# A change to a kernel

A Trainium2 kernel in raw Bass. Each change is traced through the code before it is run; then its result is given, and at the end why.

## The inputs

From the reference program:

~~~python
D_MODEL = 1024
BATCH = 1
SEQ = 1024
DEPTH = 1
DEC_BATCH = 8
DEC_SEQ = 1
PAST_LEN = 256
PAGE_SIZE = 128
N_META = 16
N_HEADS_A = 4
DH_QK = 64
DV_A = 2 * DH_QK
W_A = N_HEADS_A * DV_A
QK_W = N_HEADS_A * 2 * DH_QK
W_C = D_MODEL - W_A
CONV_WIDTH = 3
D_MIX = W_A + W_C
D_PROJ = 2 * QK_W + W_A + 3 * W_C
SPLITS = [QK_W, 2 * QK_W, 2 * QK_W + W_A, 2 * QK_W + W_A + W_C, 2 * QK_W + W_A + 2 * W_C]
N_BUCKETS = 32
MAX_EXACT = N_BUCKETS // 2
MAX_DISTANCE = 128
N_GROUPS = 4
EXPERTS_PER_GROUP = 8
N_EXPERTS = N_GROUPS * EXPERTS_PER_GROUP
TOP_K = 2
D_FF = 256
Q_BLOCK = 128
EPS = 1e-5
NEG_INF = -1e30
ATTN_SCALE = DH_QK ** -0.5
kernel_name = "hymba_diffattn_shortconv_hiermoe_step"
_drawn_inputs = setup_inputs
def setup_inputs(seed: int = 0) -> dict:
    key = jax.random.key(seed)
    ks = jax.random.split(key, 32)
    f32 = jnp.float32
    n_pages = PAST_LEN // PAGE_SIZE
    n_pool = (DEC_BATCH * n_pages * 5) // 4
    nrm = lambda kk, shape, scale=1.0: jax.random.normal(kk, shape, f32) * scale
    gain = lambda kk, shape: 1.0 + 0.02 * jax.random.normal(kk, shape, f32)
    page_table = jax.random.permutation(ks[5], n_pool)[:DEC_BATCH * n_pages]
    page_table = page_table.reshape(DEC_BATCH, n_pages).astype(jnp.int32)
    return {
        "x_prompt": nrm(ks[0], (BATCH, SEQ, D_MODEL)),
        "x_sample": nrm(ks[1], (DEC_BATCH, DEC_SEQ, D_MODEL)),
        "cache_k": nrm(ks[2], (DEPTH, n_pool, PAGE_SIZE, N_HEADS_A, 2, DH_QK)),
        "cache_v": nrm(ks[3], (DEPTH, n_pool, PAGE_SIZE, N_HEADS_A, DV_A)),
        "state_conv": nrm(ks[4], (DEPTH, DEC_BATCH, CONV_WIDTH - 1, W_C)),
        "page_table": page_table,
        "meta_tokens": nrm(ks[6], (N_META, D_MODEL)),
        "rel_bias": nrm(ks[7], (N_BUCKETS, N_HEADS_A), 0.5),
        "w_in": nrm(ks[8], (DEPTH, D_MODEL, D_PROJ), D_MODEL ** -0.5),
        "w_out": nrm(ks[9], (DEPTH, D_MIX, D_MODEL), D_MIX ** -0.5),
        "norm_attn": gain(ks[10], (DEPTH, D_MODEL)),
        "norm_ffn": gain(ks[11], (DEPTH, D_MODEL)),
        "lambda_q1": nrm(ks[12], (DEPTH, DH_QK), 0.1),
        "lambda_k1": nrm(ks[13], (DEPTH, DH_QK), 0.1),
        "lambda_q2": nrm(ks[14], (DEPTH, DH_QK), 0.1),
        "lambda_k2": nrm(ks[15], (DEPTH, DH_QK), 0.1),
        "attn_subln": gain(ks[16], (DEPTH, DV_A)),
        "conv_w": nrm(ks[17], (DEPTH, CONV_WIDTH, W_C), CONV_WIDTH ** -0.5),
        "conv_norm": gain(ks[18], (DEPTH, W_C)),
        "router_group": nrm(ks[19], (DEPTH, D_MODEL, N_GROUPS), D_MODEL ** -0.5),
        "router_expert": nrm(ks[20], (DEPTH, D_MODEL, N_EXPERTS), D_MODEL ** -0.5),
        "w_gate": nrm(ks[21], (DEPTH, N_EXPERTS, D_MODEL, D_FF), D_MODEL ** -0.5),
        "w_up": nrm(ks[22], (DEPTH, N_EXPERTS, D_MODEL, D_FF), D_MODEL ** -0.5),
        "w_down": nrm(ks[23], (DEPTH, N_EXPERTS, D_FF, D_MODEL), D_FF ** -0.5),
        "norm_final": gain(ks[24], (D_MODEL,)),
    }
def setup_inputs(seed=0):
    import zlib
    import numpy as np
    out = dict(_drawn_inputs(seed))
    spreads = {}
    factors = {'attn_subln': 3.165,
     'norm_final': 8.15,
     'norm_ffn': 3.5,
     'lambda_q2': 5.648,
     'conv_norm': 5.926}
    for name, (base, spread) in spreads.items():
        noise = np.random.default_rng([zlib.crc32(name.encode()), seed]).standard_normal(out[name].shape)
        drawn = base * np.exp(spread * noise) if base else spread * noise
        out[name] = __import__('jax').numpy.asarray(drawn.astype(out[name].dtype))
    for name, factor in factors.items():
        out[name] = (out[name] * factor).astype(out[name].dtype)
    return out
~~~

## The kernel

This version passes the check below. Parts that the changes do not touch are left out, as marked.

~~~python
from contextlib import ExitStack
import math
import numpy as np
import concourse.bass as bass
from concourse import mybir
F32 = mybir.dt.float32
F32R = mybir.dt.float32r
I32 = mybir.dt.int32
ALU = mybir.AluOpType
ACT = mybir.ActivationFunctionType
AX = mybir.AxisListType
P = 128
D = 1024
SEQ, META, DEC = 1024, 16, 8
TOK = META + SEQ + DEC
PROMPT = META + SEQ
NT = -(-TOK // P)
# ... lines 18 to 26 left out
NE, NG, EPG = 32, 4, 8
# ... lines 28 to 35 left out
CB = 96
OV = -(-TOK // CB) - 1
XB = 22
MAXB = NE + XB
# ... lines 40 to 48 left out
    cols, at = [], {}
    def put(name, a):
        a = np.broadcast_to(np.asarray(a, np.float32), (P, np.shape(a)[-1]))
        at[name] = (sum(c.shape[1] for c in cols), a.shape[1])
# ... lines 53 to 76 left out
def step_kernel(nc, I, O):
# ... lines 78 to 89 left out
    with ctx:
        cursor = [nc.sbuf_base + (-nc.sbuf_base) % 64]
        def at(name, shape, dt, offset):
            return nc.alloc_sbuf_tensor_at(name, shape, dt, offset=offset)
# ... lines 94 to 98 left out
        def keep(name, shape, dt=F32):
            size = 4 * int(np.prod(shape[1:]))
            return at(name, shape, dt, region(size))
# ... lines 102 to 105 left out
        cst = keep("cst", [P, NCST])
        NFIRST = P + 4 * NT
        def C(name, rows=P):
            a, n = CAT[name]
            return cst[0:rows, a:a + n]
        ssq = keep("ssq", [P, NT])
        rstd = keep("rstd", [P, NT])
        lamw = keep("lamw", [P, 8])
        rel33 = keep("rel33", [NE + 1, H])
        conv_w = keep("conv_w_T", [P, CJ, 3])
        conv_g = keep("conv_g_T", [P, CJ])
        subln = keep("subln", [P, P])
        cssq = keep("cssq", [P, NT])
        crstd = keep("crstd", [P, NT])
        mean_eps = keep("mean_eps", [P, NT])
        stT = keep("stT", [P, CJ, 2 * DEC])
        utail = keep("utail", [P, CJ, 10])
        logits = keep("logits", [P, NT, NG + NE])
        o_keys = region(512)
        s_keys = at("s_keys", [P, PAGES, DEC * H * 2], F32, o_keys)
        pages_sb = keep("pages_sb", [1, DEC * PAGES], I32)
# ... lines 127 to 129 left out
        ust = keep("ust", [P, UB, 20])
        hst = keep("hst", [P, 2, 4])
        gate_w = keep("gate_w", [P, 2, NT])
        addr = keep("addr", [P, 2 * NT], I32)
        slot_tok = keep("slot_tok", [P, MAXB], I32)
        xlist = keep("xlist", [P, XB + 1], I32)
        idx_cur = keep("idx_cur", [P, 4], I32)
        fst = keep("fst", [P, 4, 4])
# ... lines 138 to 144 stand in the diff
        TB = 4 * TOK + 32
        n_hi = at("n_hi", [P, KC, TOK], F32R, r0)
        n_lo = at("n_lo", [P, KC, TOK], F32R, r0 + 33536)
        r_w = r0 + 67072
        r_p = [r0 + 83456, r0 + 96448]
        r_vc = r0 + 109440
        r_kt = r0 + 113664
        r_st = r0 + 118272
        r_sc = r0 + 127488
        r_at = r0 + 144128
        r_on = r0 + 148736
        r_o = r0 + 149760
        r_c = r0 + 166528
        r_cv = r0 + 183296
# ... lines 159 to 172 left out
        o_n = at("o_n", [P, 2, P], F32, r_on)
# ... lines 174 to 206 left out
        pj = [bank(f"pj{i}") for i in range(6)]
# ... lines 208 to 221 left out
            def did(ins):
                ins.then_inc(s, 1)
                n[0] = n[0] + 1
                return n[0]
# ... lines 226 to 238 left out
        s_step = sem("s_step")
# ... lines 240 to 349 left out
        ROW_TILES = [(0, 4), (4, 8), (8, 9)]
# ... lines 351 to 427 left out
        def store_rows(sp, kind, h):
# ... lines 429 to 431 left out
            part = slice(P * h, P * (h + 1))
# ... lines 433 to 435 left out
            sp.dma_start(rows[0:P * (NT - 1), part].rearrange("(i p) c -> p i c", p=P), src[:, 0:NT - 1, :]).then_inc(s, 16)
            sp.dma_start(rows[P * (NT - 1):PROMPT, part], src[0:TAIL, NT - 1, :]).then_inc(s, 16)
            sp.dma_start(samp[:, part], src[TAIL:TAIL + DEC, NT - 1, :]).then_inc(s, 16)
# ... lines 439 to 571 left out
        def low_w(eng, n):
            eng.wait_ge(s_whi, n + 1)
            w = w_slot(n)
            eng.tensor_tensor(w_lo[w][:], w_raw[w][:], w_hi[w][:].bitcast(F32), ALU.subtract).then_inc(s_wlo, 1)
        def dve_low_wo(dve, m):
            hi, lo = (wc_hi, wc_lo) if m < 4 else (wa_hi, wa_lo)
            dve.wait_ge(s_whi, NB + m + 1)
            dve.tensor_tensor(lo[:, m % 4, :], wo_raw[m][:], hi[:, m % 4, :].bitcast(F32), ALU.subtract).then_inc(s_wol, 1)
# ... lines 580 to 590 left out
        def pool_split(pool, i, what):
# ... lines 592 to 596 left out
            pool.tensor_tensor(lo[:, i % 2, :, 0:M], src[:, :, cols(i)], hi[:, i % 2, :, 0:M].bitcast(F32), ALU.subtract).then_inc(s_csl, 1)
        def pool_ad(pool, did):
            pool.memset(c_ssum[:], 0.0).then_inc(s_cadd, 1)
            pool.wait_ge(s_first, 16)
            for i in range(NT):
# ... lines 602 to 605 left out
                pool.tensor_tensor(rstd[0:M, i:i + 1], mean_eps[0:M, i:i + 1], C("mhalf", M)[:, 0:1], ALU.pow).then_inc(s_rstd, 1)
            pool.wait_ge(s_wlo, 3)
            low_w(pool, 3)
            for s in range(SLOTS):
# ... lines 610 to 620 left out
                if s == S_CSUM + 1:
# ... lines 622 to 625 left out
                    pool.tensor_tensor(crstd[:], mean_eps[:], C("mhalf")[:, 0:NT], ALU.pow).then_inc(s_crstd, 1)
                if (i := tile_at(s, L_H)) is not None:
# ... lines 628 to 631 left out
                    pool.tensor_tensor(hst[0:M, i % 2, 2:3], hst[0:M, i % 2, 1:2], C("mhalf", M)[:, 0:1], ALU.pow).then_inc(s_hrstd, 1)
# ... lines 633 to 649 left out
        def act_evac(act, g):
# ... lines 651 to 654 left out
            part = slice(t0, t0 + tn)
            act.wait_ge(s_ch, g + 1)
            if kind == "V":
                act.activation(v_cur[:, part], src, ACT.Copy).then_inc(s_eva, 1)
            elif kind == "K":
                act.activation(kT[h % 2][:, part], src, ACT.Copy).then_inc(s_eva, 1)
            elif kind == "Q":
                act.activation(qT[h % 2][:, part], src, ACT.Copy, scale=DH ** -0.5).then_inc(s_eva, 1)
            else:
                if h >= 1 and c == 0:
                    act.wait_ge(s_cadd, h + 1)
                act.activation(hcv[:, part], src, ACT.Copy).then_inc(s_eva, 1)
# ... lines 667 to 674 left out
        def act_rows(act, kind, h):
# ... lines 676 to 680 left out
            for q, (t0, t1) in enumerate(ROW_TILES):
                M = P if t0 < 8 else LAST
                b = used_bank(act, kind, h, q)
                act.activation(dst[0:M, t0:t1, :], b[0:M, 0:P * (t1 - t0)].rearrange("p (t c) -> p t c", c=P), ACT.Copy).then_inc(s_be, 1)
# ... lines 685 to 699 left out
        def act_ad(act):
# ... lines 701 to 725 left out
            for c in range(3):
                a, b = 512 * c, min(GW, 512 * c + 512)
                act.wait_ge(s_bias, c + 1)
                act.activation(g_sb[:, a:b], pj[2 + c][0:H, 0:b - a], ACT.Copy).then_inc(s_gsb, 1)
# ... lines 730 to 732 left out
            act.activation(lamw[:, 2:4], lamw[:, 0:2], ACT.Exp).then_inc(s_lexp, 1)
            act.wait_ge(s_stT, 1)
            act.activation(stT[:].rearrange("p j s -> p (j s)"), pj[5][:, 0:CJ * 2 * DEC], ACT.Copy).then_inc(s_stT, 1)
# ... lines 736 to 740 left out
            for s in range(SLOTS):
# ... lines 742 to 802 left out
                if (t := unit_at(s, 1)) is not None:
# ... lines 804 to 808 left out
                    act.activation(junk_o[0:M, :], pj[4 + t % 2][0:M, 0:P], ACT.Square, accum_out=ust[0:M, t % UB, 15:16]).then_inc(s_osq, 1)
# ... lines 810 to 874 left out
        def pe_row_group(pe, kind, h, q):
# ... lines 876 to 879 left out
            t0, t1 = ROW_TILES[q]
# ... lines 881 to 884 left out
        def pe_flip(pe, h, q):
            pe.wait_ge(s_strin, 16 * (h + 1))
            b = use_bank(pe, "f", h, q)
            pe.matmul(b[:, 0:384], C("flip"), st_raw[:, 384 * q:384 * (q + 1)], start=True, stop=True).then_inc(s_b, 1)
# ... lines 889 to 946 left out
        def pe_ad(pe):
# ... lines 948 to 958 left out
            for c in range(3):
                a, b = 512 * c, min(GW, 512 * c + 512)
                pe.matmul(pj[2 + c][0:H, 0:b - a], rel33[:], hot_sb[:, a:b], start=True, stop=True).then_inc(s_bias, 1)
# ... lines 962 to 1084 left out
        def dve_conv(dve, did, h):
            def settle():
                dve.wait_ge(s_step, did.n[0])
# ... lines 1088 to 1098 left out
        def dve_combine(dve, did, t):
            def settle():
                dve.wait_ge(s_step, did.n[0])
# ... lines 1102 to 1111 left out
        def dve_scores(dve, did, s):
# ... lines 1113 to 1130 left out
            dve.wait_ge(s_step, did.n[0])
            dve.tensor_scalar(ust[0:M, x, 8:10], ust[0:M, x, 6:8], -1.0, None, ALU.mult).then_inc(s_nmx, 1)
        def dve_on(dve, t):
# ... lines 1134 to 1138 left out
            dve.scalar_tensor_tensor(o_n[0:M, t % 2, :], pj[4 + t % 2][0:M, 0:P], ust[0:M, x, 19:20], subln[0:M, :], ALU.mult, ALU.mult).then_inc(s_on, 1)
        def dve_ad(dve, did):
            did(dve.memset(rel33[NE:NE + 1, :], -BIG))
            did(dve.memset(u_ext[:, 0:2], 0.0))
            dve.wait_ge(s_step, did.n[0])
# ... lines 1144 to 1153 left out
            for i in range(NT):
# ... lines 1155 to 1157 left out
                for b in range(2):
                    dve.wait_ge(s_nhi, 2 * i + b + 1)
                    dve.tensor_tensor(n_lo[:, 4 * b:4 * b + 4, cols(i)], tp[b][:].rearrange("p (c t) -> p c t", c=4)[:, :, 0:M],
                                      n_hi[:, 4 * b:4 * b + 4, cols(i)].bitcast(F32), ALU.subtract).then_inc(s_nlo, 1)
# ... lines 1162 to 1167 left out
            dve.wait_ge(s_step, did.n[0])
# ... lines 1169 to 1173 left out
            dve.scalar_tensor_tensor(lamw[:, 4:5], lamw[:, 3:4], -LAM_INIT, lamw[:, 2:3], ALU.add, ALU.subtract).then_inc(s_lam, 1)
            dve.wait_ge(s_lam, 3)
            dve.wait_ge(s_bias, 3)
            for s in range(SLOTS):
# ... lines 1178 to 1197 left out
                if (i := tile_at(s, L_T)) is not None:
# ... lines 1199 to 1203 left out
                    for b in range(2):
                        part = slice(512 * b, 512 * (b + 1))
                        dve.scalar_tensor_tensor(xr[i % 2][0:M, part], pj[b][0:M, :], crstd[0:M, i:i + 1], xr[i % 2][0:M, part],
                                                 ALU.mult, ALU.add).then_inc(s_t, 1)
                if (i := tile_at(s, L_H)) is not None:
# ... lines 1209 to 1216 left out
                    for b in range(2):
                        part = slice(512 * b, 512 * (b + 1))
                        dve.tensor_tensor(h_sb[0:M, i % 2, part], pj[2 + b][0:M, :], xr[i % 2][0:M, part], ALU.add).then_inc(s_hx, 1)
# ... lines 1220 to 1237 left out
                if (i := tile_at(s, L_LG)) is not None:
                    M = ROWS[i]
                    if i == 0:
                        dve.wait_ge(s_fill, 16 * XB)
                    dve.wait_ge(s_lg, i + 1)
                    dve.tensor_copy(logits[0:M, i, :], pj[4][0:M, 0:NG + NE]).then_inc(s_lge, 1)
# ... lines 1244 to 1288 left out
        def dve_page(dve, did, n):
# ... lines 1290 to 1293 left out
            dve.wait_ge(s_step, did.n[0])
            dve.tensor_reduce(s_keys[:, g, 8 * b:8 * b + 8], prod[:].rearrange("p (g d) -> p g d", d=DH), AX.X, ALU.add).then_inc(s_pair, 1)
            dve.wait_ge(s_pair, n + 1)
        def pe_sample(pe, s):
# ... lines 1298 to 1303 left out
            elif s == S_WEIGHTS:
# ... lines 1305 to 1307 left out
                pe.matmul(smp[0:DEC * H, 256:257], C("pair", NS), p64[:, PAST:PAST + 1], start=True, stop=True).then_inc(s_smp, 1)
# ... lines 1309 to 1316 left out
        def dve_sample(dve, did, s):
            def settle():
                dve.wait_ge(s_step, did.n[0])
# ... lines 1320 to 1352 left out
        def dve_sample_weights(dve, did):
            dve.wait_ge(s_e64, 1)
            did(dve.reciprocal(st64[:, 5:6], st64[:, 4:5]))
            did(dve.scalar_tensor_tensor(st64[:, 6:7], C("odd", NS), lamw[0:NS, 4:5], C("even", NS), ALU.mult, ALU.add))
            dve.wait_ge(s_step, did.n[0])
            did(dve.tensor_tensor(st64[:, 7:8], st64[:, 5:6], st64[:, 6:7], ALU.mult))
            dve.wait_ge(s_step, did.n[0])
# ... lines 1360 to 1363 left out
        def act_sample(act):
            act.wait_ge(s_p64, 1)
            act.activation(p64[:], p64[:], ACT.Exp, bias=st64[:, 3:4], accum_out=st64[:, 4:5]).then_inc(s_e64, 1)
        def pool_sample_root(pool, did):
# ... lines 1368 to 1370 left out
            pool.tensor_tensor(st32[:, 3:4], st32[:, 2:3], C("mhalf", DEC * H)[:, 0:1], ALU.pow).then_inc(s_r32, 1)
        RD = 4
        e_at = [r0 + 83456, r0, r0 + 24576, r0 + 49152]
        e_raw = [at(f"e_raw{r}", [P, 3, 2048], F32, e_at[r]) for r in range(RD)]
        e_lo = [at(f"e_lo{r}", [P, 3, 2048], F32R, e_at[r]) for r in range(RD)]
        e_hig = [at("e_hig0", [P, 2, 2048], F32R, r_o), at("e_hig1", [P, 2, 2048], F32R, r_cv)]
        e_hid = [at("e_hid0", [P, 2048], F32R, r_o + 16384), at("e_hid1", [P, 2048], F32R, r0 + 108032)]
        xg = [at(f"xg{r}", [P, D], F32, r_sc + 4096 * r + 128 * (r // 2)) for r in range(RD)]
        xT_hi = at("xT_hi", [P, 2, KC, CB], F32R, r_o + 24576)
        xT_lo = at("xT_lo", [P, 2, KC, CB], F32R, r0 + 73728)
        yo = at("yo", [P, 2, D], F32, r0 + 116224)
# ... lines 1382 to 1384 left out
        hT_lo = at("hT_lo", [P, 2, CB], F32R, r_at + 3072)
        def e_hi(par, q):
            return e_hig[par][:, q, :] if q < 2 else e_hid[par][:]
        grp = at("grp", [P, 3, NT, NG], F32, r_on)
# ... lines 1389 to 1395 stand in the diff
        lem = at("lem", [P, NT, NE], F32, r_t + 4608)
        eq = at("eq", [P, NT, NE], F32, r_t + 5760)
        slot_f = at("slot_f", [P, NE], F32, r_t + 6912)
        mark = at("mark", [P, NT + 2, NE], F32R, r_w + 6656)
        beforeR = at("beforeR", [P, P], F32R, r_w + 8064)
        onesR = at("onesR", [P, P], F32R, r_w + 8576)
# ... lines 1402 to 1412 stand in the diff
        S_EARLY = S_D + 2 * (NT - 1) + 3
        s_rx = sem("s_rx")
        s_re = sem("s_re")
        s_mark = sem("s_mark")
        s_rank = sem("s_rank")
        s_ph = sem("s_ph")
        TE = NT - 2
        rank_ps = pj[5][:, 0:(NT + 1) * NE].rearrange("p (t e) -> p t e", e=NE)
        s_pm = sem("s_pm")
        s_slots = sem("s_slots")
        def spread(ap, dims):
            return bass.AP(tensor=ap.tensor, offset=ap.offset, ap=[list(ap.ap[0])] + dims)
        def both(ap, dims):
            return spread(ap, [[0, 2]] + dims)
        def each(ap, n, inner):
            return spread(ap, [[1, n], [0, inner]])
        def over_rows(ap, outer, n):
            return spread(ap, [[0, outer], [1, n]])
        def route_top2(dve, did, t0, t1):
            def do(ins):
                did(ins)
                dve.wait_ge(s_step, did.n[0])
            T = t1 - t0
            dve.wait_ge(s_lge, t1)
            g, e = logits[:, t0:t1, 0:NG], logits[:, t0:t1, NG:NG + NE]
            code = C("code")
            def first_max(vals, n, m, v, tmp):
                do(dve.tensor_reduce(m, vals, AX.X, ALU.max))
                do(dve.tensor_tensor(tmp, vals, each(m, T, n), ALU.is_equal))
                do(dve.tensor_tensor(tmp, tmp, over_rows(code, T, n), ALU.mult))
                do(dve.tensor_reduce(v, tmp, AX.X, ALU.max))
# ... lines 1444 to 1447 left out
            first_max(g, NG, gs[:, 0, t0:t1], gs[:, 1, t0:t1], grp[:, 0, t0:t1])
            dve.tensor_tensor(grp[:, 1, t0:t1], g, each(gs[:, 0, t0:t1], T, NG), ALU.subtract).then_inc(s_rx, 1)
            do(dve.tensor_tensor(eq[:, t0:t1], over_rows(C("codeg"), T, NE), each(gs[:, 1, t0:t1], T, NE), ALU.not_equal))
            do(dve.scalar_tensor_tensor(lem[:, t0:t1], eq[:, t0:t1], -BIG, e, ALU.mult, ALU.add))
            for c in range(2):
                first_max(lem[:, t0:t1], NE, ms[:, c, t0:t1], ev[:, c, t0:t1], eq[:, t0:t1])
                do(dve.tensor_tensor(hot2[:, c, t0:t1], over_rows(code, T, NE), each(ev[:, c, t0:t1], T, NE), ALU.is_equal))
                if c == 0:
                    do(dve.scalar_tensor_tensor(lem[:, t0:t1], hot2[:, 0, t0:t1], -3.0 * BIG, lem[:, t0:t1], ALU.mult, ALU.add))
            if t1 == NT:
                do(dve.tensor_tensor(eq[:, t0:t1], hot2[:, 0, t0:t1], hot2[:, 1, t0:t1], ALU.add))
                dve.tensor_tensor(mark[:, 1 + t0:1 + t1, :], eq[:, t0:t1], each(C("valid")[:, t0:t1], T, NE), ALU.mult).then_inc(s_mark, 1)
            else:
                dve.tensor_tensor(mark[:, 1 + t0:1 + t1, :], hot2[:, 0, t0:t1], hot2[:, 1, t0:t1], ALU.add).then_inc(s_mark, 1)
            dve.tensor_tensor(gs[:, 2, t0:t1], ms[:, 1, t0:t1], ms[:, 0, t0:t1], ALU.subtract).then_inc(s_rx, 1)
            tokens(dve, did, t0, t1)
        def tokens(dve, did, t0, t1):
            T = t1 - t0
            dve.wait_ge(s_step, did.n[0])
            for c in range(2):
                did(dve.tensor_tensor(block_tok[:, c, t0:t1], hot2[:, c, t0:t1], each(C("token1")[:, t0:t1], T, NE), ALU.mult))
        def route_rank(dve, did, t0, t1):
            T = t1 - t0
            dve.wait_ge(s_rank, 1 if t0 == 0 else 2)
# ... lines 1472 to 1483 stand in the diff
                dve.wait_ge(s_step, did.n[0])
# ... lines 1485 to 1491 stand in the diff
            do(dve.tensor_copy(slot_tok[0:CB, 0:NE], slot_f[0:CB, :]))
            dve.sem_inc(s_slots, 1)
        def route_more(dve, did, n):
            def do(ins):
# ... lines 1496 to 1511 stand in the diff
                do(dve.tensor_reduce(rk[:, 1, c], big_x[:], AX.X, ALU.add))
            elif n == 4:
                for c in range(2):
# ... lines 1515 to 1573 stand in the diff
            out = pj[5][:, 0:(NT + 1) * NE]
            pe.matmul(out, onesR[:], mark[:, 0:NT + 1, :].rearrange("p t e -> p (t e)"), start=True, stop=False)
            for t in range(TE):
                pe.matmul(out[:, NE * (t + 2):], onesR[:], spread(mark[:, t + 1, :], [[0, NT - 1 - t], [1, NE]]),
                          start=False, stop=False, skip_group_check=True)
            pe.matmul(out, beforeR[:], mark[:, 1:NT + 2, :].rearrange("p t e -> p (t e)"), start=False, stop=True).then_inc(s_rank, 1)
        def pe_r(pe):
            pe.wait_ge(s_t, 2 * NT)
            for c in range(2):
                pe.wait_ge(s_ph, c + 1)
                for t in range(TE):
                    pe.matmul(pj[1][0:CB, 0:NE], place_hot[:, c, t, :], block_tok[:, c, t, :], start=(c + t == 0), stop=False)
            pe.wait_ge(s_mark, 3)
            out = pj[5][:, 0:(NT + 1) * NE]
            for t in range(TE, NT):
                pe.matmul(out[:, NE * (t + 1):], onesR[:], spread(mark[:, t + 1, :], [[0, NT - t], [1, NE]]),
# ... lines 1590 to 1592 left out
            for c in range(2):
                pe.wait_ge(s_ph, 2 + c + 1)
                for t in range(TE, NT):
                    ins = pe.matmul(pj[1][0:CB, 0:NE], place_hot[:, c, t, :], block_tok[:, c, t, :], start=False, stop=(c == 1 and t == NT - 1))
            ins.then_inc(s_pm, 1)
# ... lines 1598 to 1606 stand in the diff
        s_lo = [sem(f"s_lo{q}") for q in range(3)]
        s_idx = sem("s_idx")
        s_xg = [sem(f"s_xg{i}") for i in range(RD)]
        s_xt = sem("s_xt")
        s_xthi = sem("s_xthi")
# ... lines 1612 to 1625 left out
        gu_bank, ht_bank, dn = [pj[0], pj[1]], pj[3], [pj[4], pj[5]]
        y_rows = y_dram.rearrange("(p b) c -> p b c", b=MAXB)
        def after(n, k):
            return not isinstance(n, int) or n >= k
        def turn(n):
            return n // RD + 1 if isinstance(n, int) else n - NE + NE // RD + 1
        def yturn(n):
            return n // 2 if isinstance(n, int) else n - NE + NE // 2
        def load_piece(sp, n, q, r, m, expert):
            if not isinstance(n, int):
                sp.wait_ge(s_dn, n)
            elif n >= RD:
                sp.wait_ge(s_dn if q == 2 else s_gu, n - RD + 1)
            w = I[("w_gate", "w_up", "w_down")[q]][0]
            if q < 2:
                src = w[bass.ds(expert, 1)].rearrange("a (p k) f -> p (a k f)", p=P)
                dst = e_raw[r][:, q, :]
            else:
                src = w[bass.ds(expert, 1)].rearrange("a (f p) c -> p (a f) c", p=P)
                dst = e_raw[r][:, q, :].rearrange("p (f c) -> p f c", f=2)
# ... lines 1646 to 1650 left out
        def high(act, n, q, r, par):
            act.wait_ge(s_er[3 * r + q], 16 * turn(n))
            if after(n, 2):
                act.wait_ge(s_dn if q == 2 else s_gu, n - 1)
            act.activation(e_hi(par, q), e_raw[r][:, q, :], ACT.Copy).then_inc(s_hi[q], 1)
# ... lines 1656 to 1667 stand in the diff
            pool.indirect_dma_start(xg[r][0:CB, :], None, hn_dram, bass.IndirectOffsetOnAxis(ap=slot_tok[0:CB, n:n + 1], axis=0),
                                    bounds_check=TOK - 1, oob_is_err=False).then_inc(s_xg[r], 16)
        def gather_more(pool, n, r):
            pool.wait_ge(s_xt, 2 * n)
            pool.tensor_copy(idx_cur[0:CB, r:r + 1], slot_tok[0:CB, bass.ds(n, 1)]).then_inc(s_idx, 1)
# ... lines 1673 to 1676 left out
        def pe_xt(pe, n, r):
            pe.wait_ge(s_xg[r], 16 * turn(n))
            rows = xg[r][0:CB, :].rearrange("s (p k) -> s k p", k=KC)
            for q in range(2):
                if after(n, 1):
                    pe.wait_ge(s_xtlo, 2 * n + q - 1)
                for c in range(4):
                    ins = pe.transpose(xb[q][:, CB * c:CB * (c + 1)], rows[:, 4 * q + c, :], C("ident")[0:CB, 0:CB])
# ... lines 1685 to 1691 left out
        def dve_xt(dve, n, par):
            for q in range(2):
                dve.wait_ge(s_xthi, 2 * n + q + 1)
                dve.tensor_tensor(xT_lo[:, par, 4 * q:4 * q + 4, :].rearrange("p c t -> p (c t)"), xb[q][:, 0:4 * CB],
                                  xT_hi[:, par, 4 * q:4 * q + 4, :].rearrange("p c t -> p (c t)").bitcast(F32), ALU.subtract).then_inc(s_xtlo, 1)
        def pe_gu(pe, n, r, par, k0, k1):
            if k0 == 0:
                pe.wait_ge(s_xtlo, 2 * n + 2)
                pe.wait_ge(s_lo[0], n + 1)
                pe.wait_ge(s_lo[1], n + 1)
                if after(n, 2):
                    pe.wait_ge(s_hh, n - 1)
            for k in range(k0, k1):
                for a, (x, w) in enumerate(((xT_hi, e_hig[par]), (xT_hi, e_lo[r]), (xT_lo, e_hig[par]))):
# ... lines 1706 to 1731 left out
        def dve_ht(dve, n):
            dve.wait_ge(s_hthi, n + 1)
            dve.tensor_tensor(hT_lo[:].rearrange("p f t -> p (f t)"), ht_bank[:, 0:2 * CB], hT_hi[:].rearrange("p f t -> p (f t)").bitcast(F32),
                              ALU.subtract).then_inc(s_htlo, 1)
        def pe_dn(pe, n, r, par):
            pe.wait_ge(s_htlo, n + 1)
            pe.wait_ge(s_lo[2], n + 1)
# ... lines 1739 to 1747 left out
        def y_half(eng, n, par, b):
# ... lines 1749 to 1751 left out
            part = slice(512 * b, 512 * (b + 1))
            if b == 0:
                eng.activation(yo[0:CB, par, part], dn[b][0:CB, :], ACT.Copy).then_inc(s_y0, 1)
            else:
                eng.tensor_copy(yo[0:CB, par, part], dn[b][0:CB, :]).then_inc(s_y1, 1)
        def more_blocks(eng, body):
            eng.wait_ge(s_slots, 2)
            extra = eng.value_load(xlist[0:1, XB:XB + 1], min_val=0, max_val=XB)
            with eng.Fori(0, XB) as x:
                with eng.If(x < extra):
                    body(NE + x, RD - 1, 1, x)
        def sp_m(sp):
# ... lines 1764 to 1770 left out
            for n in range(NE):
                if n + RD < NE:
                    for q in (1, 0):
                        load_piece(sp, n + RD, q, n % RD, n // RD + 1, n + RD)
                if n >= 1 and n + RD - 1 < NE:
                    load_piece(sp, n + RD - 1, 2, (n - 1) % RD, (n - 1) // RD + 1, n + RD - 1)
# ... lines 1777 to 1788 left out
        def pool_m(pool, did):
            pool.wait_ge(s_slots, 1)
            for w in range(2):
                pool.wait_ge(s_hst[w], 16 * (5 - w))
                pool.wait_ge(s_hnst[w], 16 * (5 - w))
            for n in range(3):
                gather(pool, n, n)
# ... lines 1796 to 1810 stand in the diff
                    store_block(act, n - 2, n % 2)
                if 0 <= n - 1 < NE:
                    act_ht(act, n - 1)
                if 2 <= n < NE:
                    high(act, n, 2, n % RD, n % 2)
                if 0 <= n < NE:
                    act_silu(act, n, n % 2)
                if 2 <= n + 2 < NE:
                    high(act, n + 2, 1, (n + 2) % RD, n % 2)
# ... lines 1820 to 1834 left out
        def dve_m(dve, did):
            for n in range(-2, NE + 1):
                if n == -2:
                    route_more(dve, did, 0)
                    route_more(dve, did, 1)
                    low(dve, 0, 1, 0, 0)
                    low(dve, 0, 0, 0, 0)
                if 1 <= n + 1 < NE:
                    low(dve, n + 1, 1, (n + 1) % RD, (n + 1) % 2)
                if 0 <= n - 1:
                    dve_ht(dve, n - 1)
                if 1 <= n + 1 < NE:
# ... lines 1847 to 1854 stand in the diff
                    dve_xt(dve, n + 2, n % 2)
            def body(n, r, par, x):
                low(dve, n, 1, r, par)
                low(dve, n, 0, r, par)
# ... lines 1859 to 1863 left out
        def pe_m(pe):
            for n in range(-2, NE + 1):
                if 0 <= n < NE:
                    pe_gu(pe, n, n % RD, n % 2, 0, KC // 2)
                if 0 <= n - 1:
                    pe_ht(pe, n - 1)
                if 0 <= n < NE:
                    pe_gu(pe, n, n % RD, n % 2, KC // 2, KC)
                if 0 <= n - 1:
# ... lines 1873 to 1880 stand in the diff
                pe_ht(pe, n)
                pe_dn(pe, n, r, par)
            more_blocks(pe, body)
        RF = 4
        f_h = [at(f"f_h{i}", [P, D], F32, r0 + 4096 * i if i < 6 else r0 + 83456 + 4096 * (i - 6)) for i in range(NT)]
        g_fin = at("g_fin", [P, D], F32, r0 + 83456 + 12288)
        f_y = at("f_y", [P, RF, 2, D], F32, r0 + 24576)
        f_o = at("f_o", [P, RF, D], F32, r0 + 57344)
        f_junk = at("f_junk", [P, D], F32, r0 + 83456 + 16384)
# ... lines 1890 to 1901 left out
        def sp_f(sp):
            def out(i):
# ... lines 1904 to 1908 left out
                elif i < NT - 1:
# ... lines 1910 to 1920 left out
        def pool_f(pool, did):
            pool.wait_ge(s_ally, 1)
            def root(i):
# ... lines 1924 to 1927 left out
                pool.tensor_tensor(fst[0:M, i % RF, 2:3], fst[0:M, i % RF, 1:2], C("mhalf", M)[:, 0:1], ALU.pow).then_inc(s_fr, 1)
# ... lines 1929 to 1939 left out
        def act_f(act):
            act.wait_ge(s_ally, 1)
            for i in range(NT):
                M = ROWS[i]
                act.wait_ge(s_fs, 2 * i + 2)
                if i >= 1:
# ... lines 1946 to 1951 stand in the diff
                M, r = ROWS[i], i % RF
                dve.wait_ge(s_fr, i + 1)
                dve.scalar_tensor_tensor(f_o[0:M, r, :], f_o[0:M, r, :], fst[0:M, r, 2:3], g_fin[0:M, :], ALU.mult, ALU.mult).then_inc(s_fn, 1)
            for i in range(NT):
# ... lines 1956 to 1960 left out
                for c in range(2):
                    dve.scalar_tensor_tensor(f_o[0:M, r, :], f_y[0:M, r, c, :], gate_w[0:M, c, i:i + 1], (f_h[i][0:M, :], f_o[0:M, r, :])[c],
# ... lines 1963 to 2005 left out
    ins = {k: nc.dram_tensor(f"in_{k}", arrays[f"in_{k}"].shape, mybir.dt.from_np(arrays[f"in_{k}"].dtype), kind="ExternalInput").ap()
           for k in inputs}
# ... lines 2008 to 2011 left out
~~~

## The check

Each version is built for the chip and then run in the instruction-level simulator with its race detector on. The run must end, and the outputs must be finite and agree with the reference within bounds. A version can fail by a data race, a semaphore race, a deadlock, NaN or inf, wrong values, a read of memory that it has not written, or a refusal by the build. The simulator fills memory that was never written with NaN and refuses most reads of bytes that still belong to an earlier tile. The race detector takes semaphore waits and drains, with what follows from them, as order. Queue order serves between TensorE's matmuls and transposes, except in the row-tile case below; on another engine it does not order a compute instruction's write after an earlier compute instruction's read, whatever the distance. It also counts as data races, when nothing orders them, two engines on one PSUM bank and 32-partition quadrant, reads included; two matmuls from different row tiles of one tiling mode into one bank and quadrant; and two Pool instructions in which different Q7 cores both read or both write the same 16 partitions, the cores being counted from each operand's start partition. A wait on an engine's compute instruction covers its earlier compute instructions. Most reads of SBUF or PSUM bytes last written under another tensor's name are refused, padding included.

## Change 1, to the kernel above

~~~diff
--- before.py
+++ after.py
@@ -138,7 +138,8 @@
         o_junk = region(512)
         junk_o = at("junk_o", [P, P], F32, o_junk)
         hot2 = keep("hot2", [P, 2, NT, NE])
-        rk = keep("rk", [P, 7, 2, NT])
+        rk0 = keep("rk0", [P, 2, NT])
+        rks = keep("rks", [P, 3, 2, NT])
         gs = keep("gs", [P, 6, NT])
         r0 = region(200192)
         STR = P * NT
@@ -1389,7 +1390,6 @@
         ms = at("ms", [P, 2, NT], F32, r_on + 448)
         ev = at("ev", [P, 2, NT], F32, r_on + 544)
         xlf = at("xlf", [P, XB + 1], F32, r_on + 640)
-        cnt = at("cnt", [P, NE], F32, r_on + 736)
         r_t = r_o + 24576
         big2 = at("big2", [P, 2, NT, NE], F32, r_t)
         block_tok = at("block_tok", [P, 2, NT, NE], F32R, r_t + 2304)
@@ -1402,11 +1402,18 @@
         place_hot = at("place_hot", [P, 2, NT, CB], F32R, r_st)
         over_e = at("over_e", [P, NE, OV], F32, r0 + 81472)
         xl = at("xl", [P, XB // 2, NE], F32, r0 + 81472)
-        nxs = at("nxs", [P, 2, 2 * NE], F32, o_junk)
         big_x = at("big_x", [P, NT, NE], F32, r0 + 79872)
         tok_x = at("tok_x", [P, 2, NT, XB], F32R, r0 + 79872)
         over2 = at("over2", [P, 2, NT, OV], F32, r0 + 181504)
-        hot_x = at("hot_x", [P, NT, XB], F32, r0 + 181504)
+        NR = 7 * 2 * NT
+        rk = pj[2][:, 0:NR].rearrange("p (i c t) -> p i c t", i=7, c=2)
+        cnt = pj[2][:, NR:NR + NE]
+        nx_ps = pj[2][:, NR + NE:NR + 3 * NE]
+        nxs = at("nxs", [P, 2, 2 * NE], F32, o_junk)
+        hot_x = pj[2][:, NR + 3 * NE:NR + 3 * NE + NT * XB].rearrange("p (t x) -> p t x", x=XB)
+        x_col = NR + 3 * NE + NT * XB
+        assert x_col + XB <= 512
+        list_x = pj[2][0:CB, x_col:x_col + XB]
         place_x = at("place_x", [P, 2, 3, CB], F32R, r0 + 124416)
         slot_x = at("slot_x", [P, XB], F32, o_keys)
         S_CONST = S_SCORES + 2
@@ -1472,12 +1479,12 @@
             for c in range(2):
                 did(dve.tensor_tensor(big2[:, c, t0:t1], rank_ps[:, t0:t1, :], hot2[:, c, t0:t1], ALU.mult))
             dve.wait_ge(s_step, did.n[0])
-            did(dve.tensor_reduce(rk[:, 0, :, t0:t1], big2[:, :, t0:t1], AX.X, ALU.add))
+            did(dve.tensor_reduce(rk0[:, :, t0:t1], big2[:, :, t0:t1], AX.X, ALU.add))
         def route_place(dve, did, t0, t1):
             T = t1 - t0
             dve.wait_ge(s_step, did.n[0])
             for c in range(2):
-                dve.tensor_tensor(place_hot[:, c, t0:t1], over_rows(C("iota128"), T, CB), each(rk[:, 0, c, t0:t1], T, CB), ALU.is_equal).then_inc(s_ph, 1)
+                dve.tensor_tensor(place_hot[:, c, t0:t1], over_rows(C("iota128"), T, CB), each(rk0[:, c, t0:t1], T, CB), ALU.is_equal).then_inc(s_ph, 1)
         def dve_r(dve, did):
             def do(ins):
                 did(ins)
@@ -1485,7 +1492,7 @@
             route_top2(dve, did, TE, NT)
             route_rank(dve, did, TE, NT)
             route_place(dve, did, TE, NT)
-            do(dve.tensor_copy(cnt[:], rank_ps[:, NT, :]))
+            do(dve.tensor_copy(cnt, rank_ps[:, NT, :]))
             dve.wait_ge(s_pm, 1)
             do(dve.tensor_scalar(slot_f[0:CB, :], pj[1][0:CB, 0:NE], 0.0, 4096.0, ALU.is_equal, ALU.mult))
             do(dve.scalar_tensor_tensor(slot_f[0:CB, :], pj[1][0:CB, 0:NE], -1.0, slot_f[0:CB, :], ALU.add, ALU.add))
@@ -1496,16 +1503,19 @@
                 did(ins)
                 dve.wait_ge(s_step, did.n[0])
             nx = [nxs[:, i, NE:2 * NE] for i in range(2)]
-            upto, below = nxs[:, 1, NE:2 * NE], nxs[:, 1, NE - 1:2 * NE - 1]
+            upto, below = nx_ps[:, NE:2 * NE], nx_ps[:, NE - 1:2 * NE - 1]
             flat = [rk[:, i].rearrange("p a b -> p (a b)") for i in range(7)]
+            sb = [rks[:, i].rearrange("p a b -> p (a b)") for i in range(3)]
             evf = ev[:].rearrange("p a b -> p (a b)")
             if n == 0:
                 did(dve.memset(nxs[:, :, 0:NE], 0.0))
-                do(dve.tensor_tensor(over_e[:], spread(cnt[:], [[1, NE], [0, OV]]), over_rows(C("over"), NE, OV), ALU.is_gt))
+                did(dve.tensor_copy(rk[:, 0], rk0[:]))
+                do(dve.tensor_tensor(over_e[:], spread(cnt, [[1, NE], [0, OV]]), over_rows(C("over"), NE, OV), ALU.is_gt))
                 do(dve.tensor_reduce(nx[0], over_e[:], AX.X, ALU.add))
             elif n == 1:
                 for i, d in enumerate((1, 2, 4, 8, 16)):
                     do(dve.tensor_tensor(nx[(i + 1) % 2], nx[i % 2], nxs[:, i % 2, NE - d:2 * NE - d], ALU.add))
+                did(dve.tensor_copy(nx_ps, nxs[:, 1, :]))
             elif n in (2, 3):
                 c = n - 2
                 do(dve.tensor_tensor(big_x[:], hot2[:, c], over_rows(below, NT, NE), ALU.mult))
@@ -1515,59 +1525,69 @@
                     did(dve.tensor_tensor(over2[:, c], each(rk[:, 0, c], NT, OV), over_rows(C("over"), NT, OV), ALU.is_ge))
                 dve.wait_ge(s_step, did.n[0])
                 do(dve.tensor_reduce(rk[:, 2], over2[:], AX.X, ALU.add))
-                do(dve.scalar_tensor_tensor(flat[3], flat[2], -float(CB), flat[0], ALU.mult, ALU.add))
+                do(dve.tensor_copy(sb[0], flat[2]))
+                do(dve.scalar_tensor_tensor(flat[3], sb[0], -float(CB), flat[0], ALU.mult, ALU.add))
                 do(dve.scalar_tensor_tensor(flat[4], flat[1], float(NE - 1) - CODE, evf, ALU.add, ALU.add))
-                do(dve.tensor_tensor(flat[4], flat[4], flat[2], ALU.add))
+                do(dve.tensor_tensor(sb[1], flat[4], sb[0], ALU.add))
             elif n == 5:
-                do(dve.scalar_tensor_tensor(flat[4], flat[2], 1.0, flat[4], ALU.min, ALU.mult))
+                do(dve.scalar_tensor_tensor(flat[4], flat[2], 1.0, sb[1], ALU.min, ALU.mult))
                 do(dve.scalar_tensor_tensor(flat[5], flat[4], CODE, evf, ALU.add, ALU.subtract))
                 for c in range(2):
-                    do(dve.tensor_tensor(hot_x[:], over_rows(C("iota128")[:, NE:MAXB], NT, XB), each(rk[:, 5, c], NT, XB), ALU.is_equal))
-                    do(dve.tensor_tensor(tok_x[:, c], hot_x[:], each(C("token1"), NT, XB), ALU.mult))
-            elif n in (6, 8, 10):
-                for j in (n - 6, n - 5):
+                    do(dve.tensor_tensor(hot_x, over_rows(C("iota128")[:, NE:MAXB], NT, XB), each(rk[:, 5, c], NT, XB), ALU.is_equal))
+                    do(dve.tensor_tensor(tok_x[:, c], hot_x, each(C("token1"), NT, XB), ALU.mult))
+            elif n in (7, 9, 11):
+                if n > 7:
+                    dve.wait_ge(s_pm, n - 6)
+                for j in (n - 7, n - 6):
                     c, t0 = j // 3, 3 * (j % 3)
                     if j >= 2:
                         dve.wait_ge(s_pm, j)
                     dve.tensor_tensor(place_x[:, j % 2], over_rows(C("iota128"), 3, CB), each(rk[:, 3, c, t0:t0 + 3], 3, CB), ALU.is_equal).then_inc(s_ph, 1)
-            elif n == 7:
-                do(dve.scalar_tensor_tensor(flat[6], flat[3], float(MAXB), flat[5], ALU.mult, ALU.add))
+            elif n == 6:
+                do(dve.tensor_copy(sb[2], flat[5]))
+                do(dve.scalar_tensor_tensor(flat[6], flat[3], float(MAXB), sb[2], ALU.mult, ALU.add))
                 did(dve.tensor_copy(addr[:], flat[6]))
-            elif n == 9:
+            elif n == 8:
+                dve.wait_ge(s_pm, 3)
                 for b in range(2):
                     part = slice(XB // 2 * b, XB // 2 * (b + 1))
                     do(dve.tensor_tensor(xl[:], each(C("iota128")[:, part], XB // 2, NE), over_rows(upto, XB // 2, NE), ALU.is_ge))
                     do(dve.tensor_reduce(xlf[:, part], xl[:], AX.X, ALU.add))
-            elif n == 11:
+            elif n == 10:
                 do(dve.tensor_scalar(xlf[:, 0:XB], xlf[:, 0:XB], float(NE - 1), None, ALU.min))
                 do(dve.tensor_copy(xlf[:, XB:XB + 1], nxs[:, 1, 2 * NE - 1:2 * NE]))
                 did(dve.tensor_copy(xlist[:], xlf[:]))
             elif n == 12:
                 dve.wait_ge(s_pm, 7)
-                do(dve.tensor_scalar(slot_x[0:CB, :], pj[2][0:CB, 0:XB], 0.0, 4096.0, ALU.is_equal, ALU.mult))
-                do(dve.scalar_tensor_tensor(slot_x[0:CB, :], pj[2][0:CB, 0:XB], -1.0, slot_x[0:CB, :], ALU.add, ALU.add))
+                do(dve.tensor_scalar(slot_x[0:CB, :], list_x, 0.0, 4096.0, ALU.is_equal, ALU.mult))
+                do(dve.scalar_tensor_tensor(slot_x[0:CB, :], list_x, -1.0, slot_x[0:CB, :], ALU.add, ALU.add))
                 did(dve.tensor_copy(slot_tok[0:CB, NE:MAXB], slot_x[0:CB, :]))
-            elif n == 13:
-                dve.wait_ge(s_re, 4)
-                do(dve.tensor_reduce(gs[:, 3, :], grp[:, 2], AX.X, ALU.add))
-                do(dve.tensor_scalar(gs[:, 5, :], gs[:, 4, :], 1.0, None, ALU.add))
-                do(dve.tensor_tensor(gs[:, 3, :], gs[:, 3, :], gs[:, 5, :], ALU.mult))
-                do(dve.reciprocal(gate_w[:, 0, :], gs[:, 3, :]))
-                do(dve.tensor_tensor(gate_w[:, 1, :], gate_w[:, 0, :], gs[:, 4, :], ALU.mult))
+                dve.wait_ge(s_step, did.n[0])
                 dve.sem_inc(s_slots, 1)
+        def gates(dve, did):
+            def do(ins):
+                did(ins)
+                dve.wait_ge(s_step, did.n[0])
+            dve.wait_ge(s_re, 4)
+            do(dve.tensor_reduce(gs[:, 3, :], grp[:, 2], AX.X, ALU.add))
+            do(dve.tensor_scalar(gs[:, 5, :], gs[:, 4, :], 1.0, None, ALU.add))
+            do(dve.tensor_tensor(gs[:, 3, :], gs[:, 3, :], gs[:, 5, :], ALU.mult))
+            do(dve.reciprocal(gate_w[:, 0, :], gs[:, 3, :]))
+            do(dve.tensor_tensor(gate_w[:, 1, :], gate_w[:, 0, :], gs[:, 4, :], ALU.mult))
         def act_route_consts(act):
             act.wait_ge(s_wol, 8)
             act.activation(beforeR[:], C("before"), ACT.Copy).then_inc(s_re, 1)
             act.activation(onesR[:], C("ones"), ACT.Copy).then_inc(s_re, 1)
+        def act_gates(act):
+            act.wait_ge(s_rx, 6)
+            act.activation(grp[:, 2], grp[:, 1], ACT.Exp).then_inc(s_re, 1)
+            act.activation(gs[:, 4, :], gs[:, 2, :], ACT.Exp).then_inc(s_re, 1)
         def act_r(act):
+            act_gates(act)
             act.wait_ge(s_hx, 2 * NT)
             act.wait_ge(s_dm, 2 * NT)
             for q in (1, 0, 2):
                 high(act, 1, q, 1, 1)
-        def act_gates(act):
-            act.wait_ge(s_rx, 6)
-            act.activation(grp[:, 2], grp[:, 1], ACT.Exp).then_inc(s_re, 1)
-            act.activation(gs[:, 4, :], gs[:, 2, :], ACT.Exp).then_inc(s_re, 1)
         def pe_rank_early(pe):
             pe.wait_ge(s_mark, 2)
             pe.wait_ge(s_re, 2)
@@ -1598,9 +1618,9 @@
         def pe_more(pe, n):
             for j in (n - 7, n - 6):
                 c, t0 = j // 3, 3 * (j % 3)
-                pe.wait_ge(s_ph, 4 + j + 1)
+                pe.wait_ge(s_ph, 4 + n - 5)
                 for t in range(3):
-                    ins = pe.matmul(pj[2][0:CB, 0:XB], place_x[:, j % 2, t, :], tok_x[:, c, t0 + t, :], start=(j + t == 0), stop=(j + t == 7))
+                    ins = pe.matmul(list_x, place_x[:, j % 2, t, :], tok_x[:, c, t0 + t, :], start=(j + t == 0), stop=(j + t == 7))
                 ins.then_inc(s_pm, 1)
         s_er = [sem(f"s_er{i}") for i in range(3 * RD)]
         s_hi = [sem(f"s_hi{q}") for q in range(3)]
@@ -1656,12 +1676,6 @@
         def low(eng, n, q, r, par):
             eng.wait_ge(s_hi[q], n + 1)
             eng.tensor_tensor(e_lo[r][:, q, :], e_raw[r][:, q, :], e_hi(par, q).bitcast(F32), ALU.subtract).then_inc(s_lo[q], 1)
-        def low_quarters(pool, n, r, par):
-            pool.wait_ge(s_hi[2], n + 1)
-            for j in range(4):
-                part = slice(512 * j, 512 * (j + 1))
-                ins = pool.tensor_tensor(e_lo[r][:, 2, part], e_raw[r][:, 2, part], e_hi(par, 2)[:, part].bitcast(F32), ALU.subtract)
-            ins.then_inc(s_lo[2], 1)
         def gather(pool, n, r):
             if n >= RD:
                 pool.wait_ge(s_xt, 2 * (n - RD) + 2)
@@ -1796,15 +1810,13 @@
             for n in range(NE):
                 if n + 3 < NE:
                     gather(pool, n + 3, (n + 3) % RD)
-                low_quarters(pool, n, n % RD, n % 2)
+                low(pool, n, 2, n % RD, n % 2)
             def body(n, r, par, x):
                 gather_more(pool, n, r)
-                low_quarters(pool, n, r, par)
+                low(pool, n, 2, r, par)
             more_blocks(pool, body)
         def act_m(act):
             for n in range(-2, NE + 2):
-                if n == 1:
-                    act_gates(act)
                 if 2 <= n + 1 < NE:
                     high(act, n + 1, 0, (n + 1) % RD, (n + 1) % 2)
                 if 0 <= n - 2:
@@ -1847,8 +1859,8 @@
                     low(dve, n + 1, 0, (n + 1) % RD, (n + 1) % 2)
                 if 0 <= n < NE:
                     dve_mult(dve, n, n % 2)
-                if n >= 2:
-                    route_more(dve, did, n)
+                if n >= 3:
+                    route_more(dve, did, n - 1)
                 if 0 <= n - 1:
                     y_half(dve, n - 1, (n - 1) % 2, 1)
                 if n + 2 < NE:
@@ -1873,8 +1885,8 @@
                     pe_dn(pe, n - 1, (n - 1) % RD, (n - 1) % 2)
                 if n + 2 < NE:
                     pe_xt(pe, n + 2, (n + 2) % RD)
-                if n in (7, 9, 11):
-                    pe_more(pe, n)
+                if n - 1 in (7, 9, 11):
+                    pe_more(pe, n - 1)
             def body(n, r, par, x):
                 pe_xt(pe, n, r)
                 pe_gu(pe, n, r, par, 0, KC)
@@ -1946,6 +1958,7 @@
                     act.wait_ge(s_fq, i)
                 act.activation(f_junk[0:M, :], f_o[0:M, i % RF, :], ACT.Square, accum_out=fst[0:M, i % RF, 0:1]).then_inc(s_fq, 1)
         def dve_f(dve, did):
+            gates(dve, did)
             dve.wait_ge(s_ally, 1)
             dve.wait_ge(s_dconst, 64)
             def norm(i):
~~~

### Trace

**Step 1, the hunks.**
1. `rk` leaves SBUF; `rk0` [P,2,9] and `rks` [P,3,2,9] come in.
2. `cnt` at `r_on + 736` goes.
3. `rk`, `cnt`, `nx_ps`, `hot_x`, `list_x` become column ranges of `pj[2]`; `nxs` stays at `o_junk`.
4. `route_rank`/`route_place` use `rk0`.
5. `dve_r` copies `cnt` into `pj[2]`.
6. `route_more`: `nx_ps` copy, `sb` staging, renumbered stages, new `s_pm` waits, `s_slots` moved to stage 12, `gates` split off.
7. `act_gates` moves to the head of `act_r`.
8. `pe_more`: wait is `4 + n - 5`, output is `list_x`.
9. `low_quarters` becomes `low`.
10. `act_m` loses `act_gates`.
11. DVE runs `route_more(n - 1)` from n = 3; PE runs `pe_more(n - 1)`.
12. `dve_f` begins with `gates`.

**Step 2, layout of `pj[2]`.** TOK = 1048, NT = 9, so NR = 126. `rk` holds columns 0-125, `cnt` 126-157, `nx_ps` 158-221, `hot_x` 222-419 (198 columns) and `list_x` 420-441. That is below 512 and disjoint. SBUF shrinks: 504 bytes of `rk` give way to 72 + 216.

**Step 3, does any VectorE instruction take two PSUM inputs?** The Trainium skill's PSUM page says a second PSUM input reads as zeros.
- `over_e`: `cnt` PSUM, constant SBUF.
- Stages 2 and 3: `hot2` SBUF, `below` PSUM.
- Stage 4: `flat[3]` takes `sb[0]` SBUF and `flat[0]` PSUM; `flat[4]` takes `flat[1]` PSUM and `evf` SBUF; `sb[1]` takes `flat[4]` PSUM and `sb[0]` SBUF.
- Stage 5: `flat[2]` with `sb[1]`; `flat[4]` with `evf`; `rk[:, 5, c]` with a constant; `hot_x` with a constant.
- Stage 6: `flat[3]` with `sb[2]`.
- Stage 8: constant with `upto`. Stage 12: `list_x` with `slot_x`.

One PSUM input each. All PSUM outputs are fp32, so the four-byte write rule holds. Pool and DMA touch none of it: `addr`, `xlist` and `slot_tok` remain in SBUF.

**Step 4, values and first writes.** `rk[:, 0]` is copied from `rk0` at stage 0, before its first read at stage 4. `rk[:, 1]` comes from stages 2 and 3, `rk[:, 2]` from stage 4. The five scan steps go 0→1→0→1→0→1, so the result is in `nxs[:, 1]`, which is copied whole to `nx_ps`, zeros included; `below` begins at column 31 of it, a written zero. The formula min(rk2,1)·(rk1 + NE−1−CODE + ev + rk2) + CODE − ev is unchanged.

**Step 5, is the unsettled `nx_ps` copy visible at stage 2?** `did(dve.tensor_copy(nx_ps, nxs[:, 1, :]))` has no wait behind it, and stage 2 reads `below` at once. Between them lies `low(dve, 0, 1, 0, 0)`, a later DVE instruction that increments `s_lo[1]`. `pe_gu(0)` waits on `s_lo[1]` >= 1, and by DVE trip 3 `dve_ht` has waited on `s_hthi`, whose producer follows that PE work. A wait on an engine's compute instruction covers its earlier compute instructions, so the copy is ordered. The `rk[:, 0]` copy is settled by the `do` right after it.

**Step 6, PE against DVE on bank 2.** Any access of both engines to quadrants 0-2 must be ordered. `s_ph` stands at 4 after the two `route_place` calls; `s_pm` is 1 after `pe_r`.
- DVE trip 8, stage 7: j = 0, 1 read `rk[:, 3]`, `s_ph` → 6. PE trip 8, `pe_more(7)`: waits `4 + 7 - 5` = 6 for both j, so both DVE reads, and every earlier one including the `addr` copy, are done. `s_pm` → 3.
- Trip 9, stage 8: `dve.wait_ge(s_pm, 3)` before reading `upto`.
- Trip 10, stage 9: waits 3, then `s_ph` → 8; `pe_more(9)` waits 8, `s_pm` → 5. `place_x` slots 0 and 1 were read by j = 0, 1, done at 3.
- Trip 11, stage 10: `xlf`, `nxs`, `xlist`, all SBUF, so running beside `pe_more(9)` is harmless.
- Trip 12, stage 11: waits 11 − 6 = 5, `s_ph` → 10; `pe_more(11)` waits 10, `s_pm` → 7.
- Trip 13, stage 12: waits 7, reads `list_x`.

The old per-j wait would have let j = 0 run beside DVE's read for j = 1; the new count closes that.

**Step 7, does the start flag damage the bank?** `start=(j + t == 0)` is true once, and clears bits over the whole bank, not data. `rk[:, 3]` and `upto` are read later and keep their bytes. Later matmuls address only columns 420-441, whose bits the first one set, so they add. DVE writes neither set nor clear bits, and none go to this bank after stage 6. Stop falls at j = 5, t = 2.

**Step 8, earlier users of `pj[2]`.** The first new write is `cnt` in `dve_r`, after `route_top2` waited `s_lge` = 9. The last logits depend on the last h tile, whose `pj[2 + b]` read by DVE came earlier and fed that chain. PE's writes there precede that read. In the expert phase the printed banks are `pj[0]`, `pj[1]`, `pj[3]`, `pj[4]`, `pj[5]`; the definition of `xb` is left out.

**Step 9, deadlock?** PE trip 8 waits for DVE stage 7, which follows `dve_ht(7)` and `dve_mult(8)`; their PE inputs precede `pe_more` in trip 8. DVE stage 8 is one trip later than its PE producer. Trips 10/12 and 12/13 have the same shape. No cycle is seen.

**Step 10, the moved gates.** `act_r` first waits `s_rx` = 6: three `route_top2` calls of two increments, as `s_mark` = 3 confirms. The last is at the head of `dve_r`, needing only logits. The call order of `act_r` is left out; by its name it follows the slot loop. `grp[:, 2]` lies at `r_on` + 288 to 432, `r_on` = r0 + 148736. Until `dve_f`, no printed tensor reaches it: `hT_lo` ends at 147968, `e_hig0` starts at 149760, and phase-f tensors end below 104000. `gates` waits `s_re` = 4 and settles each step before `gate_w` is used by DVE.

**Step 11, `s_slots` and `low`.** Stage 12 waits on `s_step` before `sem_inc`, covering `xlist`, `slot_tok` and `addr`. No printed `s_slots` waiter reads `gate_w`. `low(pool, n, 2, …)` writes the same 2048 columns with one increment of `s_lo[2]`, as before.

**Step 12, weighing.** No fault was found in the printed lines. The riskiest new access is DVE reading `rk` and `upto` in the bank PE accumulates into; the `s_pm` waits at stages 8, 9 and 11 and `pe.wait_ge(s_ph, 4 + n - 5)` close it. The unseen `xb` banks and the call order remain as residual risk. A pass is forecast.

Verdict before the run: it passes the check (chance of passing: 83 in 100).

### Result

The version passed the check.

## Why change 1 passed

A near version failed with a data race:

~~~text
PsumBankConflict: PSUM bank conflict (core 0): PE WRITE(pj2) and the earlier DVE READ(pj2) both use PSUM bank 2, partitions 0-31, and nothing orders them: the earlier instruction is DVE instruction #831 and engine PE is only synchronized with DVE instructions through #826.
Prior Instruction I-5467 : DVE TensorCopy wait:S[s_step]>=256 out=[dt.int32@addr_69_set:[[18, 128], [1, 18]]] in=[dt.float32@pj2_set+108:[[512, 128], [1, 18]]]  update:S[s_step]++1
[cut]
~~~

From that version to this one:

~~~diff
--- before.py
+++ after.py
@@ -1536,20 +1536,23 @@
                     do(dve.tensor_tensor(hot_x, over_rows(C("iota128")[:, NE:MAXB], NT, XB), each(rk[:, 5, c], NT, XB), ALU.is_equal))
                     do(dve.tensor_tensor(tok_x[:, c], hot_x, each(C("token1"), NT, XB), ALU.mult))
-            elif n in (6, 8, 10):
-                for j in (n - 6, n - 5):
+            elif n in (7, 9, 11):
+                if n > 7:
+                    dve.wait_ge(s_pm, n - 6)
+                for j in (n - 7, n - 6):
                     c, t0 = j // 3, 3 * (j % 3)
                     if j >= 2:
                         dve.wait_ge(s_pm, j)
                     dve.tensor_tensor(place_x[:, j % 2], over_rows(C("iota128"), 3, CB), each(rk[:, 3, c, t0:t0 + 3], 3, CB), ALU.is_equal).then_inc(s_ph, 1)
-            elif n == 7:
+            elif n == 6:
                 do(dve.tensor_copy(sb[2], flat[5]))
                 do(dve.scalar_tensor_tensor(flat[6], flat[3], float(MAXB), sb[2], ALU.mult, ALU.add))
                 did(dve.tensor_copy(addr[:], flat[6]))
-            elif n == 9:
+            elif n == 8:
+                dve.wait_ge(s_pm, 3)
                 for b in range(2):
                     part = slice(XB // 2 * b, XB // 2 * (b + 1))
                     do(dve.tensor_tensor(xl[:], each(C("iota128")[:, part], XB // 2, NE), over_rows(upto, XB // 2, NE), ALU.is_ge))
                     do(dve.tensor_reduce(xlf[:, part], xl[:], AX.X, ALU.add))
-            elif n == 11:
+            elif n == 10:
                 do(dve.tensor_scalar(xlf[:, 0:XB], xlf[:, 0:XB], float(NE - 1), None, ALU.min))
                 do(dve.tensor_copy(xlf[:, XB:XB + 1], nxs[:, 1, 2 * NE - 1:2 * NE]))
@@ -1616,5 +1619,5 @@
             for j in (n - 7, n - 6):
                 c, t0 = j // 3, 3 * (j % 3)
-                pe.wait_ge(s_ph, 4 + j + 1)
+                pe.wait_ge(s_ph, 4 + n - 5)
                 for t in range(3):
                     ins = pe.matmul(list_x, place_x[:, j % 2, t, :], tok_x[:, c, t0 + t, :], start=(j + t == 0), stop=(j + t == 7))
~~~

The placement likeliest to break was routing scratch in `pj[2]`, the bank where `pe_more` accumulates `list_x`. Disjoint columns do not help: the PSUM skill page counts collisions by bank and quadrant, reads included, and the message applies that rule.

The near version ran the `addr` copy in stage 7, after stage 6 had issued its two `s_ph` increments. `pe.wait_ge(s_ph, 4 + j + 1)` therefore covered `place_x` but not that copy. The message's int32 TensorCopy into `addr` reads `pj2_set+108`, which is `flat[6]` (6 × 18), while PE writes `pj2`; PE was synchronized only through #826, and the copy is #831.

Here the copy sits in stage 6, ahead of stage 7's increments to 6. `pe.wait_ge(s_ph, 4 + n - 5)` gives 6, 8 and 10, so both reads of a pair and everything earlier on DVE finish before the matmuls. In return, `dve.wait_ge(s_pm, 3)` guards `upto`, and `dve.wait_ge(s_pm, n - 6)` (3, then 5) guards the later `rk[:, 3]` reads. With the reads now in the same trip as `pe_more`, the lower `s_ph` count would let the j = 0 matmul run beside the j = 1 read (not run). In the near version those reads came a trip earlier, and the wait of `pe_dn` on `s_htlo` already ordered that pair. With `rk` in SBUF, the old order shared no such bank.

On a chip. No chip run of this version is shown, and a pass in the simulator leaves that open.

The trace in hindsight. The forecast was right. Step 6 decided it: it followed `s_ph` through 6, 8, 10 and `s_pm` through 3, 5, 7, and named the `addr` copy among the reads covered before PE writes, which is the pair likely meant by the near version's message. The recount agrees: `list_x` spans columns 420-441, and 504 bytes give way to 288.

Step 8 rested on the left-out definition of `xb`, and step 10 on the left-out call order of `act_r`. The pass settles both for the simulator: no bank conflict in `pj[2]`, and no deadlock from the earlier `act_gates`.

To carry over. When scratch moves into a PSUM bank that TensorE also writes, list every other engine's read and write of that bank in the quadrants TensorE writes, whatever its columns, and check that the semaphore count PE waits for comes after the last of them before its matmuls, and that later reads and writes wait for PE's count.
